# A change to a kernel

A Trainium2 kernel in raw Bass. Each change is traced through the code before it is run; then its result is given, and at the end why.

## The inputs

From the reference program:

~~~python
D_MODEL = 1024
BATCH = 1
SEQ = 256
DEPTH = 2
HEAD_DIM = 64
A_HEADS = 8
A_KV = 2
B_HEADS = 8
B_KV = 2
C_HEADS = 16
D_FF = 2816
GRID_W = 64
Q_BLOCK = 128
WINDOW = 128
NA_KH = 8
NA_KW = 16
ROPE_THETA = 10000.0
EPS = 1e-6
EVEN_IN = (A_HEADS + 2 * A_KV + B_HEADS + 2 * B_KV) * HEAD_DIM
EVEN_OUT = (A_HEADS + B_HEADS) * HEAD_DIM
ODD_IN = 3 * C_HEADS * HEAD_DIM
ODD_OUT = C_HEADS * HEAD_DIM
NEG_INF = -1e30
DEPTH_2 = 1
N_META = 16
BLK = 128
META_BLK = BLK
MLA_HEADS = 6
MLA_Q_RANK = 256
MLA_KV_RANK = 128
MLA_NOPE = 64
MLA_ROPE = 32
MLA_V = 64
DIFF_HEADS = 4
DIFF_QK = 32
DIFF_V = 2 * DIFF_QK
SWA_HEADS = 6
SWA_KV_HEADS = 2
SWA_HD = 64
REL_BUCKETS = 32
REL_MAX_DIST = 128
N_BIAS_HEADS = DIFF_HEADS + SWA_HEADS
D_FF_2 = -(-(8 * D_MODEL) // (3 * 256)) * 256
NEG_INF_2 = -1e30
D_IN = sum(IN_WIDTHS)
IN_OFFSETS = tuple(sum(IN_WIDTHS[:i + 1]) for i in range(len(IN_WIDTHS) - 1))
D_MIX = MLA_HEADS * MLA_V + DIFF_HEADS * DIFF_V + SWA_HEADS * SWA_HD
def setup_inputs(seed=0):
    out = dict(first_inputs(seed))
    for name, value in second_inputs(seed + 1).items():
        if name != "x":
            out[name + "_2"] = value
    return out
def setup_inputs(seed=0):
    import zlib
    import numpy as np
    out = dict(_drawn_inputs(seed))
    spreads = {}
    factors = {'a_q_norm': 5.744,
     'a_k_norm': 6.304,
     'b_sink': 8.0,
     'c_rel_bias': 2.761,
     'attn_norm_2': 3.943,
     'mla_q_norm_2': 8.0,
     'mla_kv_norm_2': 8.0,
     'diff_lambda_2': 64.0,
     'diff_subln_2': 39.177,
     'swa_sinks_2': 43.236,
     'ffn_norm_2': 4.041,
     'final_norm_2': 8.119}
    for name, (base, spread) in spreads.items():
        noise = np.random.default_rng([zlib.crc32(name.encode()), seed]).standard_normal(out[name].shape)
        drawn = base * np.exp(spread * noise) if base else spread * noise
        out[name] = __import__('jax').numpy.asarray(drawn.astype(out[name].dtype))
    for name, factor in factors.items():
        out[name] = (out[name] * factor).astype(out[name].dtype)
    return out
~~~

## The kernel

This version passes the check below. Parts that the changes do not touch are left out, as marked.

~~~python
import math
from contextlib import ExitStack
import numpy as np
import concourse.bass as bass
from concourse import mybir
F32 = mybir.dt.float32
F32R = mybir.dt.float32r
ACT = mybir.ActivationFunctionType
ALU = mybir.AluOpType
AX = mybir.AxisListType
P = 128
D = 1024
SEQ = 256
TT = SEQ // P
KT = D // P
FF = 2816
FT = FF // P
RING = 6
BLK = 1024
AHEAD = 5
# ... lines 21 to 25 left out
META = 16
# ... lines 27 to 42 left out
S_Q, S_K, S_V, S_KDUP, S_DO = 1824, 2400, 2976, 3360, 3616
# ... lines 44 to 77 left out
        "ident": np.eye(P), "cos1": tiles(c1), "sin1": tiles(s1),
# ... lines 79 to 82 left out
def constants():
    parts = constant_parts()
# ... lines 85 to 87 left out
CONST_AT = {}
# ... lines 89 to 93 left out
FIRST = [sum(n for _, n in STEPS[:i]) for i in range(len(STEPS))]
BLOCKS = sum(n for _, n in STEPS)
class Unit:
    def __init__(self, u, q, k, base, rows, bias=None, mask=None, sink=None, t=None, v=None,
                 out=None, diff=None):
        self.u, self.q, self.k, self.base, self.rows = u, q, k, base, rows
# ... lines 100 to 158 left out
def build(nc, a, out):
    ctx = ExitStack()
    with ctx:
        def sb(name, shape, dt=F32):
            return ctx.enter_context(nc.sbuf_tensor("sb_" + name, shape, dt))
        def sem(name):
            return ctx.enter_context(nc.semaphore(name))
        w_raw = sb("w_raw", [P, RING, BLK])
        w_hi = sb("w_hi", [P, RING, BLK], F32R)
# ... lines 168 to 174 stand in the diff
        qt = sb("qt", [P, 11, SEQ])
        kt = sb("kt", [P, 10, KEYS2])
        prob = sb("prob", [P, N_PB, TT, KEYS2])
# ... lines 178 to 181 left out
        ones = sb("ones", [P, P])[:, :]
        gain_last = sb("gain_last", [P, D])[:, :]
        gain_rows = sb("gain_rows", [9 * KT, P])[:, :]
        gain_t = sb("gain_t", [P, 10 * KT])[:, :]
# ... lines 186 to 195 left out
        gu = ctx.enter_context(nc.psum_tensor("gu", [P, 2, 2, 512], F32))
        y = ctx.enter_context(nc.psum_tensor("y", [P, 4, 512], F32))
        def const_of(name):
            at, w = CONST_AT[name]
# ... lines 200 to 202 left out
        ident = const_of("ident")
        flat = work[:, :, :].rearrange("p t c -> p (t c)")
        halves = flat[:, 0:1024].rearrange("p (b w c) -> p b w c", b=2, w=2)
        sums = flat[:, 1024:2048].rearrange("p (b w c) -> p b w c", b=2, w=2)
        tanhs = flat[:, 2048:2560].rearrange("p (b c) -> p b c", b=2)
        gated = flat[:, 2560:3072].rearrange("p (b c) -> p b c", b=2)
# ... lines 209 to 215 stand in the diff
        inner_sq = flat[:, 0:2048].rearrange("p (b c) -> p b c", b=4)
        diag6 = prob[:, 2, 0, 0:SEQ]
# ... lines 218 to 221 left out
        sq_sum, mean_sq, rstd = small[:, 0:24], small[:, 24:48], small[:, 48:72]
# ... lines 223 to 230 left out
        lam_prod = small[:, 352:416]
        q_gain, k_gain = head_gain[:, 0:HD], head_gain[:, HD:2 * HD]
# ... lines 233 to 244 stand in the diff
        half_copied, gu_summed, tanh_done, gated_ready = sem("half_copied"), sem("gu_summed"), sem("tanh_done"), sem("gated_ready")
        hidden_ready, hidden_hi, hidden_split = sem("hidden_ready"), sem("hidden_hi"), sem("hidden_split")
        y_first, dve_step, y_bank = sem("y_first"), sem("dve_step"), sem("y_bank")
        proj_ready, head_sums, head_rstd, prep_done = sem("proj_ready"), sem("head_sums"), sem("head_rstd"), sem("prep_done")
        meta_ready, job_done, job_copied = sem("meta_ready"), sem("job_done"), sem("job_copied")
        scores_ready, max_ready, exp_ready = sem("scores_ready"), sem("max_ready"), sem("exp_ready")
        probs_ready, probs_turned, probs_t_ready = sem("probs_ready"), sem("probs_turned"), sem("probs_t_ready")
# ... lines 252 to 258 stand in the diff
        NORMS = [0, 1, 2, 3, 4, 5, 7, 8]
        INDEX = {j: i for i, j in enumerate(NORMS)}
        GAIN_AT = {0: 0, 3: 1, 1: 2, 4: 3, 2: 4, 5: 5, 6: 6, 7: 8, 8: 7}
        GAIN_COL = {j: KT * (9 if j == 7 else at) for j, at in GAIN_AT.items()}
        FINAL, INNER, META_NORM = 9, 6, 10
        RSTD_COL = {j: 2 * i for j, i in INDEX.items()} | {FINAL: 16, INNER: 18, META_NORM: 20}
# ... lines 265 to 281 left out
        FFN_NORMS = [0, 2, 3, 5, 8]
        NORM_OF = {"even": 1, "odd": 4, "second": 7}
        BLOCKS_BEFORE = {1: FIRST[1], 2: FIRST[3], 3: FIRST[4], 4: FIRST[5], 5: FIRST[7], 6: FIRST[8], 7: FIRST[10]}
# ... lines 285 to 323 left out
        def _(sp):
# ... lines 325 to 329 left out
            def ffn_loads(n0, gate, up, down):
# ... lines 331 to 333 left out
                def columns(n, slot, f):
                    load(n, slot % RING, gate_v[:, :, bass.ds(f * P, P)], (KT, P))
                    load(n + 1, (slot + 1) % RING, up_v[:, :, bass.ds(f * P, P)], (KT, P))
                def rows(n, slot, f):
                    src = down[bass.ds(f * P, P), :].rearrange("p (k c) -> p k c", k=1)
                    load(n, slot % RING, src, (1, D))
                columns(n0, n0, 0)
                first = 0
                if n0 == 0:
                    columns(2, 2, 1)
                    rows(4, 4, 0)
# ... lines 345 to 359 stand in the diff
                for i in range(2):
                    if b < 16:
# ... lines 362 to 366 left out
                    sp.dma_start(dst, src).then_inc(bias_loaded[b % N_BT], 16)
            for t in range(TT):
                sp.dma_start(x_rows[:, t, :], a["x"][0, t * P:(t + 1) * P, :]).then_inc(x_loaded, 16)
# ... lines 370 to 391 left out
            for t in range(TT):
                sp.wait_ge(xn_ready, t + 1)
                sp.dma_start(out[0, t * P:(t + 1) * P, :], xn[:, t, :]).then_inc(stored, 16)
            sp.wait_ge(stored, 16 * TT)
        @block.gpsimd
        def _(pool):
            steps = [0]
            def chain(ins):
# ... lines 400 to 421 stand in the diff
                    r7, m7 = rstd[:, c:c + TT], mean_sq[:, c:c + TT]
                    chain(power(r6, mean_sq[:, RSTD_COL[INNER]:RSTD_COL[INNER] + TT]))
                    chain(nc.gpsimd.tensor_tensor(m7, m7, r6, ALU.mult))
                    chain(nc.gpsimd.tensor_tensor(m7, m7, r6, ALU.mult))
                    chain(nc.gpsimd.tensor_scalar(m7, m7, 1.0, EPS, ALU.mult, ALU.add))
                    chain(power(r7, m7))
                    nc.gpsimd.tensor_tensor(r7, r7, r6, ALU.mult).then_inc(rstd_ready, 1)
                    for t in range(TT):
                        ins = nc.gpsimd.tensor_scalar(diag6[:, t * P:(t + 1) * P], ident, r6[:, t:t + 1], None, ALU.mult)
# ... lines 431 to 443 stand in the diff
                power(rstd[0:rows, c:c + 1], mean_sq[0:rows, c:c + 1], rows).then_inc(sem_out, 1)
            def head_norm(count, c0, c1, width, rows=P):
                pool.wait_ge(head_sums, count)
                chain(nc.gpsimd.tensor_scalar(hmean[0:rows, c0:c1], hsum[0:rows, c0:c1], 1.0 / width, EPS, ALU.mult, ALU.add))
                nc.gpsimd.tensor_tensor(hrstd[0:rows, c0:c1], hmean[0:rows, c0:c1],
                                        minus_half[0:rows, :].broadcast_to([rows, c1 - c0]), ALU.pow).then_inc(head_rstd, 1)
# ... lines 450 to 483 left out
            def biases(b0, n):
                for b in range(b0, b0 + n):
# ... lines 486 to 489 left out
                        mask = table("causal" if b < 16 + DIFF_H else "window")
                    w = SEQ if b < 16 else KEYS2
                    tile = bias_t[:, b % N_BT, :, 0:w]
                    nc.gpsimd.tensor_tensor(tile, tile, mask, ALU.add).then_inc(bias_ready, 1)
            nc.gpsimd.memset(minus_half, -0.5)
            nc.gpsimd.memset(ones, 1.0)
            chain(nc.gpsimd.memset(meta_t[:, KT * 2 * META:].bitcast(F32), 0.0))
            for step in PLAN:
                if step[0] == "norm":
                    norm_rstd(step[1])
                if step == ("norm", 0):
# ... lines 501 to 503 left out
                if step == ("norm", 5):
                    pool.wait_ge(x_updated, 4 * 6)
# ... lines 506 to 533 left out
        def _(act):
            def split_hi(n, slot, loads, w=BLK, first=False):
                act.wait_ge(loaded[slot], 16 * loads)
                if not first:
                    act.wait_ge(block_used, n - RING + 1)
                nc.scalar.activation(w_hi[:, slot, 0:w], w_raw[:, slot, 0:w], ACT.Copy).then_inc(hi_done, 1)
            def split_any(n):
                if n < BLOCKS:
                    split_hi(n, n % RING, n // RING + 1, WIDTH_OF[n], n < RING)
            def norm(j):
# ... lines 544 to 551 stand in the diff
                        nc.scalar.activation(act_t[:, k, 0:SEQ], x[:, k, :], ACT.Copy, scale=gain_t[:, g + k:g + k + 1]).then_inc(h_hi, 1)
                    if j == 0 and b == 1:
                        split_any(0)
                        split_any(1)
                    if j > 0:
                        nc.scalar.activation(x_sq[:, b, :], x_bank(b), ACT.Square).then_inc(squares, 1)
                if j == 0:
                    split_any(2)
                    for b in range(4):
                        nc.scalar.activation(x_sq[:, b, :], x_bank(b), ACT.Square).then_inc(squares, 1)
# ... lines 562 to 571 left out
            def meta_to_hi():
                act.wait_ge(meta_turned, 1)
                nc.scalar.activation(meta_v[:, :, 0, :], y[:, 2, 0:KT * META].rearrange("p (k c) -> p k c", k=KT), ACT.Copy).then_inc(meta_hi, 1)
            def final_norm():
                for t in range(TT):
                    if t == 0:
                        act.wait_ge(y_first, 1)
                    else:
                        act.wait_ge(block_used, BLOCKS)
# ... lines 581 to 583 left out
            def copy_half(n, b, w):
                act.wait_ge(block_used, n + 1)
                nc.scalar.activation(halves[:, b, w, :], gu[:, b, w, SEQ:2 * SEQ], ACT.Copy).then_inc(half_copied, 1)
# ... lines 587 to 611 stand in the diff
                        tile = i * 2 + (tile0 + b)
                        def split(c):
                            uses = (n0 + 3 * b + c) // RING
                            split_hi(base + c, (n0 + 3 * b + c) % RING, i + (uses + 1))
# ... lines 616 to 618 left out
                        copy_half(base, b, 1)
                        split(6)
                        hidden_to_hi(tile, base - 2, b)
# ... lines 622 to 641 stand in the diff
                    act.wait_ge(job_done, j0 + j + 1)
                    src = y[0:rows, (j0 + j) % 4, 0:w]
                    if len(dst.shape) == 3:
                        src = src.rearrange("p (a c) -> p a c", a=dst.shape[1])
                    nc.scalar.activation(dst, src, ACT.Copy, scale=scale).then_inc(job_copied, 1)
# ... lines 647 to 689 left out
            def latent_copy(step):
# ... lines 691 to 697 left out
                else:
                    t = step - 3
                    rows, k_dst, v_dst = (P, wcol(t, S_K, 576), wcol(t, S_V, 384)) if t < 2 else (
# ... lines 701 to 708 left out
            def mix(kind, n0):
# ... lines 710 to 748 left out
                else:
                    at = (3, 4) if kind == "even" else (5, 7)
                    copy_jobs(kind, 0, at[0])
                    exp(units[0])
                    copy_jobs(kind, at[0], at[1])
# ... lines 754 to 774 stand in the diff
                if step[0] == "mix":
                    mix(step[2], FIRST[step[1]])
            final_norm()
        @block.vector
        def _(dve):
            steps = [0]
            def chain(ins):
                steps[0] += 1
                ins.then_inc(dve_step, 1)
                dve.wait_ge(dve_step, steps[0])
            def split_lo(n, slot, w=BLK):
                dve.wait_ge(hi_done, n + 1)
                nc.vector.tensor_tensor(w_lo[:, slot, 0:w], w_raw[:, slot, 0:w], w_hi[:, slot, 0:w].bitcast(F32),
                                        ALU.subtract).then_inc(lo_done, 1)
            def split_any(n):
                if n < BLOCKS:
# ... lines 791 to 798 stand in the diff
                if version == 0:
                    dve.wait_ge(x_turned, b + 1)
                    ins = nc.vector.tensor_copy(x_bank(b), y[:, b, :])
                else:
                    if b < 3:
                        dve.wait_ge(y_bank, 3 * (version - 1) + b + 1)
                    else:
                        dve.wait_ge(block_used, BLOCKS_BEFORE[version])
                    ins = nc.vector.scalar_tensor_tensor(out=x_bank(b), in0=y[:, b, :], scalar=scale, in1=x_bank(b), op0=ALU.mult, op1=ALU.add)
                ins.then_inc(x_updated, 1)
# ... lines 809 to 814 left out
            def boundary(j, scale):
# ... lines 816 to 827 left out
                to_x(i, 2, scale)
                to_lo(j, 1)
# ... lines 830 to 835 stand in the diff
                if j == 7:
                    c6 = RSTD_COL[INNER]
                    nc.vector.tensor_scalar(mean_sq[:, c6:c6 + TT], y[:, 0, 0:TT], 1.0 / D, EPS, ALU.mult, ALU.add)
# ... lines 839 to 841 left out
                ins.then_inc(mean_ready, 1)
# ... lines 843 to 850 left out
            def meta_norm():
                dve.wait_ge(meta_rstd, 1)
                c = RSTD_COL[META_NORM]
                nc.vector.scalar_tensor_tensor(out=meta_xn[0:META, :], in0=meta_x[0:META, :], scalar=rstd[0:META, c:c + 1],
                                               in1=gain_meta, op0=ALU.mult, op1=ALU.mult).then_inc(meta_xn_ready, 1)
# ... lines 856 to 859 left out
            def final_norm():
                for t in range(TT):
                    dve.wait_ge(out_rstd, t + 1)
                    c = RSTD_COL[FINAL] + t
                    nc.vector.scalar_tensor_tensor(out=xn[:, t, :], in0=y[:, 2 * t:2 * t + 2, :].rearrange("p h c -> p (h c)"),
                                                   scalar=rstd[:, c:c + 1], in1=gain_last, op0=ALU.mult, op1=ALU.mult).then_inc(xn_ready, 1)
# ... lines 866 to 871 stand in the diff
                dve.wait_ge(tanh_done, tile + 1)
                nc.vector.scalar_tensor_tensor(out=gated[:, b, :], in0=tanhs[:, b, :], scalar=1.0, in1=sums[:, b, 0, :],
                                               op0=ALU.add, op1=ALU.mult).then_inc(gated_ready, 1)
            def times_up(tile, b):
                dve.wait_ge(gated_ready, tile + 1)
# ... lines 877 to 907 stand in the diff
                for i in range(tiles):
                    nc.vector.tensor_tensor(tmp1[:, i], v[:, i], c4[:, i], ALU.mult)
# ... lines 910 to 948 left out
            def even_groups(n0):
                def split(g, c):
                    split_any(n0 + AHEAD + 4 * g + c)
# ... lines 952 to 997 left out
            def second_groups(n0):
                def split(g, c):
                    split_any(n0 + AHEAD + 4 * g + c)
# ... lines 1001 to 1155 left out
            for step in PLAN:
                if step[0] in ("ffn", "mix"):
                    next_n = FIRST[step[1] + (2 if step[0] == "mix" else 1)] + AHEAD if step[1] < 10 else BLOCKS
# ... lines 1159 to 1169 stand in the diff
                        split_any(next_n - 1)
                if step[0] == "ffn":
                    ffn(FIRST[step[1]], FT * step[2])
# ... lines 1173 to 1175 left out
                    scale = 1.0
            final_norm()
        @block.tensor
# ... lines 1179 to 1186 stand in the diff
                        k = 2 * b + c
# ... lines 1188 to 1195 stand in the diff
                            ins = nc.tensor.matmul(y[:, 0, s * TT + t:s * TT + t + 1], sq_acc[:, s, c * SEQ + t * P:c * SEQ + (t + 1) * P],
                                                   ones[:, 0:1], start=(c == 0), stop=(c == 1))
                ins.then_inc(sums_made, 1)
            def first_tile(n, j):
                i = INDEX[j]
                for k in range(KT):
                    pe.wait_ge(h_split, 8 * i + k + 1)
                    for w in range(2):
                        s = (n + w) % RING
                        if k == 0:
                            pe.wait_ge(lo_done, n + w + 1)
                        cols = slice(k * P, (k + 1) * P)
                        parts = [(w_hi, 2 * SEQ), (w_lo, SEQ)]
# ... lines 1209 to 1212 left out
                                                   start=(k == 0 and q == 0), stop=(k == KT - 1 and q == 1))
                        if k == KT - 1:
                            ins.then_inc(block_used, 1)
# ... lines 1216 to 1227 stand in the diff
                            parts.reverse()
                        for i, (part, width) in enumerate(parts):
# ... lines 1230 to 1236 stand in the diff
                    for c in range(2):
# ... lines 1238 to 1248 stand in the diff
                    tok = slice(t * P, (t + 1) * P)
# ... lines 1250 to 1258 stand in the diff
                    for h in range(2):
                        for c in range(4):
                            nc.tensor.matmul(y[:, 2 * t + h, c * P:(c + 1) * P], x[:, 4 * h + c, t * P:(t + 1) * P], ident,
# ... lines 1262 to 1277 stand in the diff
                if rows:
                    add_x()
# ... lines 1280 to 1295 stand in the diff
                    if g >= 2:
                        pe.wait_ge(proj_ready, g0 + g - 1)
                    if kind == "second" and g >= 2:
                        pe.wait_ge(meta_ready, g - 1)
                    for q in range(4):
# ... lines 1301 to 1304 left out
                        pe.wait_ge(lo_done, n + 1)
# ... lines 1306 to 1341 left out
            def latent(step):
# ... lines 1343 to 1360 left out
                if step >= 3:
                    t = step - 3
                    rows = P if t < 2 else META
# ... lines 1364 to 1367 left out
            def unit_scores(un):
# ... lines 1369 to 1374 left out
                rows = slice(un.base, un.base + un.rows)
# ... lines 1376 to 1380 left out
            def turn_probs(un):
# ... lines 1382 to 1385 left out
                for c in range(2 if width_of(un) == SEQ else 3):
                    n = P if c < 2 else META
                    for t in range(TT):
                        at = c * SEQ + t * P
# ... lines 1390 to 1470 left out
            def mix(kind, n0, j):
# ... lines 1472 to 1490 left out
                else:
                    pe.wait_ge(meta_ready, 4)
                    pe.wait_ge(diag6_ready, 1)
                    nc.tensor.matmul(gu[:, 1, 1, 0:SEQ], ones, diag6, start=True, stop=True).then_inc(row6_made, 1)
# ... lines 1495 to 1501 left out
                attention(units, sum(JOBS["swa" if kind == "second" else kind]))
                pe.wait_ge(out_split, PAIRS_AFTER[kind])
# ... lines 1504 to 1511 stand in the diff
                    j = step[1]
                if step[0] == "ffn":
# ... lines 1514 to 1535 left out
~~~

## The check

Each version is built for the chip and then run in the instruction-level simulator with its race detector on. The run must end, and the outputs must be finite and agree with the reference within bounds. A version can fail by a data race, a semaphore race, a deadlock, NaN or inf, wrong values, a read of memory that it has not written, or a refusal by the build. The simulator fills memory that was never written with NaN and refuses most reads of bytes that still belong to an earlier tile.

## Change 1, to the kernel above

~~~diff
--- before.py
+++ after.py
@@ -168,7 +168,7 @@
         w_lo = sb("w_lo", [P, RING, BLK], F32R)
         act_t = sb("act_t", [P, KT, 2 * SEQ], F32R)
         meta_t = sb("meta_t", [P, KT * 2 * META + P - 2 * META + META], F32R)
-        hid_t = sb("hid_t", [P, 2, 2, SEQ], F32R)
+        hid_t = sb("hid_t", [P, 3, 2, SEQ], F32R)
         x = sb("x", [P, KT, SEQ])
         work = sb("work", [P, TT, WORK])
         mwork = sb("mwork", [P, MWORK])
@@ -209,7 +209,6 @@
         hidden = flat[:, 3072:3584].rearrange("p (b c) -> p b c", b=2)
         xn = flat[:, 3584:3584 + TT * D].rearrange("p (t c) -> p t c", t=TT)
         x_sq = flat[:, 3584:5632].rearrange("p (b c) -> p b c", b=4)
-        rstd_diag = flat[:, 5632:5888]
         rstd_row = flat[:, 6016:6272]
         sq_acc = flat[:, 6272:7296].rearrange("p (b c) -> p b c", b=2)
         x_rows = bias_t[:, :, :, :].rearrange("p b t c -> p (b t c)")[:, 0:TT * D].rearrange("p (t c) -> p t c", t=TT)
@@ -233,12 +232,14 @@
         cq_gain, ckv_gain, sub_gain = head_gain[:, 128:384], head_gain[:, 384:512], head_gain[:, 512:576]
         loaded = [sem(f"loaded{i}") for i in range(RING)]
         gain_rows_loaded, gain_turned, gain_ready = sem("gain_rows_loaded"), sem("gain_turned"), sem("gain_ready")
+        gains_loaded = sem("gains_loaded")
         bias_loaded = [sem(f"bias_loaded{i}") for i in range(N_BT)]
         x_loaded, consts_loaded, stored, dist_stored = sem("x_loaded"), sem("consts_loaded"), sem("stored"), sem("dist_stored")
         hi_done, lo_done, block_used = sem("hi_done"), sem("lo_done"), sem("block_used")
         squares, pool_step, rstd_ready, xn_ready = sem("squares"), sem("pool_step"), sem("rstd_ready"), sem("xn_ready")
         x_turned, h_hi, h_split, x_updated = sem("x_turned"), sem("h_hi"), sem("h_split"), sem("x_updated")
-        inner_squares, sums_added, sums_made, mean_ready = sem("inner_squares"), sem("sums_added"), sem("sums_made"), sem("mean_ready")
+        inner_squares, inner_added = sem("inner_squares"), sem("inner_added")
+        sums_added, sums_made, mean_ready = sem("sums_added"), sem("sums_made"), sem("mean_ready")
         diag6_ready, row6_made, row6_copied, x_scaled = sem("diag6_ready"), sem("row6_made"), sem("row6_copied"), sem("x_scaled")
         meta_squares, meta_rstd, meta_xn_ready, meta_turned = sem("meta_squares"), sem("meta_rstd"), sem("meta_xn_ready"), sem("meta_turned")
         meta_hi, meta_split, out_squares, out_rstd = sem("meta_hi"), sem("meta_split"), sem("out_squares"), sem("out_rstd")
@@ -252,7 +253,7 @@
         pv_done, out_hi, out_split = sem("pv_done"), sem("out_hi"), sem("out_split")
         bias_ready, lam_sums, lam_exp, dist_done, dist_ready = sem("bias_ready"), sem("lam_sums"), sem("lam_exp"), sem("dist_done"), sem("dist_ready")
         tables_ready, diff_hi, diff_split = sem("tables_ready"), sem("diff_hi"), sem("diff_split")
-        diag_ready, row_made, row_copied, scaled = sem("diag_ready"), sem("row_made"), sem("row_copied"), sem("scaled")
+        row_made, row_copied, scaled = sem("row_made"), sem("row_copied"), sem("scaled")
         expanded, ident_loaded = sem("expanded"), sem("ident_loaded")
         diff_copied, latent_made = sem("diff_copied"), sem("latent_made")
         latent_copied, pool_kdup, latent_loaded = sem("latent_copied"), sem("pool_kdup"), sem("latent_loaded")
@@ -345,15 +346,19 @@
                     columns(5, 5, 2)
                     rows(7, 7, 1)
                     first = 1
-                with sp.Fori(first, FT // 2 - 1) as i:
+                with sp.Fori(first, FT // 2 - 2) as i:
                     n = i * 6 + (n0 + 2)
                     columns(n, n0 + 2, i * 2 + 1)
                     rows(n + 2, n0 + 4, i * 2)
                     columns(n + 3, n0 + 5, i * 2 + 2)
                     rows(n + 5, n0 + 7, i * 2 + 1)
-                columns(n0 + 3 * FT - 4, n0 + 3 * FT - 4, FT - 1)
-                rows(n0 + 3 * FT - 2, n0 + 3 * FT - 2, FT - 2)
-                rows(n0 + 3 * FT - 1, n0 + 3 * FT - 1, FT - 1)
+                n = n0 + 3 * FT
+                columns(n - 10, n - 10, FT - 3)
+                rows(n - 8, n - 8, FT - 4)
+                columns(n - 7, n - 7, FT - 2)
+                columns(n - 5, n - 5, FT - 1)
+                for f in (3, 2, 1):
+                    rows(n - f, n - f, FT - f)
             def load_bias(b):
                 if b >= N_BT:
                     sp.wait_ge(max_ready, LAST_OF_BIAS[b - N_BT] + 1)
@@ -400,22 +405,20 @@
                 steps[0] += 1
                 ins.then_inc(pool_step, 1)
                 pool.wait_ge(pool_step, steps[0])
-            def sum_squares(done, into, base):
-                nc_sq = [x_sq[:, b, :] for b in range(4)] if into == 0 else [inner_sq[:, b, :] for b in range(4)]
-                acc = sq_acc[:, into, :]
-                pool.wait_ge(done, base + 2)
-                chain(nc.gpsimd.tensor_tensor(acc, nc_sq[0], nc_sq[1], ALU.add))
-                pool.wait_ge(done, base + 3)
-                chain(nc.gpsimd.tensor_tensor(acc, acc, nc_sq[2], ALU.add))
-                pool.wait_ge(done, base + 4)
-                nc.gpsimd.tensor_tensor(acc, acc, nc_sq[3], ALU.add).then_inc(sums_added, 1)
+            def sum_inner_squares():
+                acc = sq_acc[:, 1, :]
+                pool.wait_ge(inner_squares, 2)
+                chain(nc.gpsimd.tensor_tensor(acc, inner_sq[:, 0, :], inner_sq[:, 1, :], ALU.add))
+                pool.wait_ge(inner_squares, 3)
+                chain(nc.gpsimd.tensor_tensor(acc, acc, inner_sq[:, 2, :], ALU.add))
+                pool.wait_ge(inner_squares, 4)
+                nc.gpsimd.tensor_tensor(acc, acc, inner_sq[:, 3, :], ALU.add).then_inc(inner_added, 1)
             def power(dst, src, rows=P):
                 return nc.gpsimd.tensor_tensor(dst, src, minus_half[0:rows, :].broadcast_to([rows, src.shape[1]]), ALU.pow)
             def norm_rstd(j):
                 i, c = INDEX[j], RSTD_COL[j]
-                sum_squares(squares, 0, 4 * i)
                 if j == 7:
-                    sum_squares(inner_squares, 1, 0)
+                    sum_inner_squares()
                 pool.wait_ge(mean_ready, i + 1)
                 if j == 7:
                     r6 = rstd[:, RSTD_COL[INNER]:RSTD_COL[INNER] + TT]
@@ -431,13 +434,6 @@
                     ins.then_inc(diag6_ready, 1)
                     return
                 power(rstd[:, c:c + TT], mean_sq[:, c:c + TT]).then_inc(rstd_ready, 1)
-                if j in FFN_NORMS:
-                    if j == 0:
-                        pool.wait_ge(ident_loaded, 16)
-                    pool.wait_ge(rstd_ready, i + 1)
-                    for t in range(TT):
-                        ins = nc.gpsimd.tensor_scalar(rstd_diag[:, t * P:(t + 1) * P], ident, rstd[:, c + t:c + t + 1], None, ALU.mult)
-                    ins.then_inc(diag_ready, 1)
             def rows_rstd(done, count, rows, c, sem_out):
                 pool.wait_ge(done, count)
                 chain(nc.gpsimd.tensor_scalar(mean_sq[0:rows, c:c + 1], sq_sum[0:rows, c:c + 1], 1.0 / D, EPS, ALU.mult, ALU.add))
@@ -544,8 +540,8 @@
                 i, g = INDEX[j], GAIN_COL[j]
                 if j == 0:
                     act.wait_ge(gain_ready, 1)
-                if j == 7:
-                    act.wait_ge(gain_ready, 2)
+                if j == 1:
+                    act.wait_ge(gain_ready, 3)
                 for b in range(4):
                     act.wait_ge(x_updated, 4 * i + b + 1)
                     for k in (2 * b, 2 * b + 1):
@@ -587,25 +583,29 @@
             def tanh(tile, b):
                 act.wait_ge(scaled, tile * 2 + 1)
                 nc.scalar.activation(tanhs[:, b, :], sums[:, b, 0, :], ACT.Tanh, scale=0.5).then_inc(tanh_done, 1)
-            def hidden_to_hi(tile, n_free, b):
+            def hidden_to_hi(tile, n_free, b, h=None):
                 act.wait_ge(hidden_ready, tile + 1)
                 if n_free is not None:
                     act.wait_ge(block_used, n_free + 1)
-                nc.scalar.activation(hid_t[:, b, 0, :], hidden[:, b, :], ACT.Copy).then_inc(hidden_hi, 1)
+                nc.scalar.activation(hid_t[:, b if h is None else h, 0, :], hidden[:, b, :], ACT.Copy).then_inc(hidden_hi, 1)
             def ffn(n0, tile0):
-                for f in (0, 1):
-                    n = n0 + 3 * f
-                    n_gate, n_up = (n, n + 1) if f == 0 else (n - 1, n)
-                    copy_half(n_gate, f, 0)
-                    if f == 0:
-                        act.wait_ge(row_made, tile0 // FT + 1)
-                        nc.scalar.activation(rstd_row, y[:, 0, 0:SEQ], ACT.Copy).then_inc(row_copied, 1)
-                    split_any(n + 5)
-                    tanh(tile0 + f, f)
-                    copy_half(n_up, f, 1)
-                    split_any(n + 6)
-                    hidden_to_hi(tile0 + f, None, f)
-                    split_any(n + 7)
+                copy_half(n0, 0, 0)
+                copy_half(n0 + 1, 0, 1)
+                split_any(n0 + 5)
+                act.wait_ge(row_made, tile0 // FT + 1)
+                nc.scalar.activation(rstd_row, y[:, 0, 0:SEQ], ACT.Copy).then_inc(row_copied, 1)
+                tanh(tile0, 0)
+                hidden_to_hi(tile0, None, 0)
+                split_any(n0 + 6)
+                split_any(n0 + 7)
+                n = n0 + 3
+                copy_half(n - 1, 1, 0)
+                split_any(n + 5)
+                tanh(tile0 + 1, 1)
+                copy_half(n, 1, 1)
+                split_any(n + 6)
+                hidden_to_hi(tile0 + 1, None, 1)
+                split_any(n + 7)
                 with act.Fori(1, FT // 2 - 1) as i:
                     for b in (0, 1):
                         base = i * 6 + (n0 + 3 * b)
@@ -622,20 +622,19 @@
                         split(7)
                 if tile0 == 0:
                     meta_square()
-                for f in (FT - 2, FT - 1):
-                    n = n0 + 3 * f
-                    copy_half(n - 1, f % 2, 0)
-                    if f < FT - 1:
-                        split_any(n + 5)
-                    tanh(tile0 + f, f % 2)
-                    if f == FT - 1:
-                        split_any(n + 5)
-                    copy_half(n, f % 2, 1)
-                    if f < FT - 1:
-                        split_any(n + 6)
-                    hidden_to_hi(tile0 + f, n - 2, f % 2)
-                    for c in (7,) if f < FT - 1 else (6, 7):
-                        split_any(n + c)
+                n = n0 + 3 * FT
+                copy_half(n - 7, 0, 0)
+                split_any(n - 1)
+                tanh(tile0 + FT - 2, 0)
+                copy_half(n - 6, 0, 1)
+                split_any(n)
+                hidden_to_hi(tile0 + FT - 2, n - 8, 0)
+                split_any(n + 1)
+                copy_half(n - 5, 1, 0)
+                tanh(tile0 + FT - 1, 1)
+                copy_half(n - 4, 1, 1)
+                hidden_to_hi(tile0 + FT - 1, None, 1, 2)
+                split_any(n + 2)
             def copy_jobs(kind, first=0, end=None):
                 j0, _ = JOBS[kind]
                 for j, (_, rows, w, dst, scale) in list(enumerate(jobs_of(kind)))[first:end]:
@@ -754,21 +753,25 @@
                     exp(units[1])
                     copy_jobs(kind, at[1])
                 attention(units)
-                for k in range(KT):
+                for k in range(KT - 2):
                     split_any(n)
                     n += 1
             WIDTH_OF = widths()
             meta_v = meta_t[:, 0:KT * 2 * META].rearrange("p (k s c) -> p k s c", k=KT, s=2)
+            act.dma_start(gain_rows[0:2 * KT, :], a["ffn1_norm"].rearrange("l (k p) -> (l k) p", p=P)).then_inc(gain_rows_loaded, 16)
             act.dma_start(const[:, 0:P], a["const"][:, 0:P]).then_inc(ident_loaded, 16)
-            for at, name in enumerate(("ffn1_norm", "mix_norm", "ffn2_norm")):
-                act.dma_start(gain_rows[2 * KT * at:2 * KT * (at + 1), :], a[name].rearrange("l (k p) -> (l k) p", p=P)).then_inc(gain_rows_loaded, 16)
+            for at, name in ((1, "mix_norm"), (2, "ffn2_norm")):
+                act.dma_start(gain_rows[2 * KT * at:2 * KT * (at + 1), :], a[name].rearrange("l (k p) -> (l k) p", p=P)).then_inc(gains_loaded, 16)
             for at, src in ((6, a["final_norm"]), (7, a["ffn_norm_2"][0]), (8, a["attn_norm_2"][0])):
-                act.dma_start(gain_rows[KT * at:KT * (at + 1), :], src.rearrange("(k p) -> k p", p=P)).then_inc(gain_rows_loaded, 16)
+                act.dma_start(gain_rows[KT * at:KT * (at + 1), :], src.rearrange("(k p) -> k p", p=P)).then_inc(gains_loaded, 16)
             for step in PLAN:
                 if step[0] == "norm":
                     norm(step[1])
                     if step[1] == 0:
                         for n in range(3, AHEAD):
+                            split_any(n)
+                    else:
+                        for n in range(BLOCKS_BEFORE[INDEX[step[1]]] + AHEAD - 2, BLOCKS_BEFORE[INDEX[step[1]]] + AHEAD):
                             split_any(n)
                 if step[0] == "ffn":
                     ffn(FIRST[step[1]], FT * step[2])
@@ -791,8 +794,11 @@
                     split_lo(n, n % RING, WIDTH_OF[n])
             def gain_columns():
                 dve.wait_ge(gain_turned, 1)
-                nc.vector.tensor_copy(gain_t[:, 0:9 * KT], gu[:, 1, 1, 0:9 * KT]).then_inc(gain_ready, 1)
-                dve.wait_ge(gain_ready, 1)
+                nc.vector.tensor_copy(gain_t[:, 0:2 * KT], gu[:, 1, 1, 0:2 * KT]).then_inc(gain_ready, 1)
+            def other_gains():
+                dve.wait_ge(gain_turned, 2)
+                nc.vector.tensor_copy(gain_t[:, 2 * KT:9 * KT], y[:, 3, 2 * KT:9 * KT]).then_inc(gain_ready, 1)
+                dve.wait_ge(gain_ready, 2)
                 g6, g7 = KT * GAIN_AT[6], KT * GAIN_AT[7]
                 nc.vector.tensor_tensor(gain_t[:, 9 * KT:10 * KT], gain_t[:, g6:g6 + KT], gain_t[:, g7:g7 + KT], ALU.mult).then_inc(gain_ready, 1)
             def to_x(version, b, scale):
@@ -830,6 +836,14 @@
                 to_x(i, 3, scale)
                 to_lo(j, 2)
                 to_lo(j, 3)
+            def add_squares(j):
+                i, acc = INDEX[j], sq_acc[:, 0, :]
+                dve.wait_ge(squares, 4 * i + 2)
+                chain(nc.vector.tensor_tensor(acc, x_sq[:, 0, :], x_sq[:, 1, :], ALU.add))
+                dve.wait_ge(squares, 4 * i + 3)
+                chain(nc.vector.tensor_tensor(acc, acc, x_sq[:, 2, :], ALU.add))
+                dve.wait_ge(squares, 4 * i + 4)
+                nc.vector.tensor_tensor(acc, acc, x_sq[:, 3, :], ALU.add).then_inc(sums_added, 1)
             def mean_of(j):
                 dve.wait_ge(sums_made, INDEX[j] + 1)
                 c = RSTD_COL[j]
@@ -866,6 +880,7 @@
             def add_half(tile, b, w):
                 dve.wait_ge(half_copied, tile * 2 + (w + 1))
                 nc.vector.tensor_tensor(sums[:, b, w, :], gu[:, b, w, 0:SEQ], halves[:, b, w, :], ALU.add).then_inc(gu_summed, 1)
+            def over_rms_of(tile, b, w):
                 dve.wait_ge(gu_summed, tile * 2 + (w + 1))
                 nc.vector.tensor_tensor(sums[:, b, w, :], sums[:, b, w, :], rstd_row, ALU.mult).then_inc(scaled, 1)
             def gate(tile, b):
@@ -877,31 +892,51 @@
                 dve.wait_ge(scaled, tile * 2 + 2)
                 nc.vector.scalar_tensor_tensor(out=hidden[:, b, :], in0=gated[:, b, :], scalar=0.5, in1=sums[:, b, 1, :],
                                                op0=ALU.mult, op1=ALU.mult).then_inc(hidden_ready, 1)
-            def hidden_to_lo(tile, b):
+            def hidden_to_lo(tile, b, h=None):
                 dve.wait_ge(hidden_hi, tile + 1)
-                nc.vector.tensor_tensor(hid_t[:, b, 1, :], hidden[:, b, :], hid_t[:, b, 0, :].bitcast(F32),
+                h = b if h is None else h
+                nc.vector.tensor_tensor(hid_t[:, h, 1, :], hidden[:, b, :], hid_t[:, h, 0, :].bitcast(F32),
                                         ALU.subtract).then_inc(hidden_split, 1)
             def ffn(n0, tile0):
-                def period(tile, b, split, last=False):
+                def period(tile, b, split):
                     add_half(tile, b, 0)
-                    if not last:
-                        split(5)
+                    over_rms_of(tile, b, 0)
+                    split(5)
                     gate(tile, b)
                     add_half(tile, b, 1)
+                    over_rms_of(tile, b, 1)
                     times_up(tile, b)
-                    if not last:
-                        split(6)
+                    split(6)
                     hidden_to_lo(tile, b)
-                    split(5 if last else 7)
+                    split(7)
+                add_half(tile0, 0, 0)
+                add_half(tile0, 0, 1)
+                split_lo(n0 + 5, (n0 + 5) % RING)
                 dve.wait_ge(row_copied, tile0 // FT + 1)
-                with dve.Fori(0, FT // 2 - 1) as i:
+                over_rms_of(tile0, 0, 0)
+                over_rms_of(tile0, 0, 1)
+                gate(tile0, 0)
+                times_up(tile0, 0)
+                hidden_to_lo(tile0, 0)
+                split_lo(n0 + 6, (n0 + 6) % RING)
+                split_lo(n0 + 7, (n0 + 7) % RING)
+                period(tile0 + 1, 1, lambda c: split_lo(n0 + 3 + c, (n0 + 3 + c) % RING))
+                with dve.Fori(1, FT // 2 - 1) as i:
                     for b in (0, 1):
                         period(i * 2 + (tile0 + b), b,
                                lambda c: split_lo(i * 6 + (n0 + 3 * b + c), (n0 + 3 * b + c) % RING))
                 if tile0 == 0:
                     meta_norm()
-                for f in (FT - 2, FT - 1):
-                    period(tile0 + f, f % 2, lambda c: split_any(n0 + 3 * f + c), f == FT - 1)
+                period(tile0 + FT - 2, 0, lambda c: split_any(n0 + 3 * (FT - 2) + c))
+                tile = tile0 + FT - 1
+                add_half(tile, 1, 0)
+                over_rms_of(tile, 1, 0)
+                gate(tile, 1)
+                add_half(tile, 1, 1)
+                over_rms_of(tile, 1, 1)
+                times_up(tile, 1)
+                hidden_to_lo(tile, 1, 2)
+                split_any(n0 + 3 * FT + 2)
             def rope(v, cos, sin, half, outs, tmp1, tmp2):
                 rows, tiles, heads, w = v.shape
                 c4 = cos[:, :, None, :].broadcast_to([rows, tiles, heads, w])
@@ -1159,11 +1194,14 @@
                 if step[0] == "norm":
                     j = step[1]
                     boundary(j, scale)
+                    add_squares(j)
                     if j == 0:
                         for n in range(2, AHEAD):
                             split_lo(n, n)
                     else:
                         split_any(next_n - 2)
+                    if j == 0:
+                        other_gains()
                     if j in FFN_NORMS:
                         mean_of(j)
                     if j > 0:
@@ -1179,8 +1217,8 @@
         def _(pe):
             def first_transposes():
                 pe.wait_ge(ident_loaded, 16)
-                pe.wait_ge(gain_rows_loaded, 16 * 6)
-                nc.tensor.transpose(gu[:, 1, 1, 0:9 * KT], gain_rows[:, :], ident[0:9 * KT, 0:9 * KT]).then_inc(gain_turned, 1)
+                pe.wait_ge(gain_rows_loaded, 16)
+                nc.tensor.transpose(gu[:, 1, 1, 0:2 * KT], gain_rows[0:2 * KT, :], ident[0:2 * KT, 0:2 * KT]).then_inc(gain_turned, 1)
                 pe.wait_ge(x_loaded, 16 * TT)
                 for b in range(4):
                     for c in range(2):
@@ -1188,8 +1226,14 @@
                         for t in range(TT):
                             ins = nc.tensor.transpose(y[:, b, c * SEQ + t * P:c * SEQ + (t + 1) * P], x_rows[:, t, k * P:(k + 1) * P], ident)
                     ins.then_inc(x_turned, 1)
+            def other_gains():
+                pe.wait_ge(gains_loaded, 16 * 5)
+                pe.wait_ge(x_updated, 4)
+                nc.tensor.transpose(y[:, 3, 0:9 * KT], gain_rows[:, :], ident[0:9 * KT, 0:9 * KT]).then_inc(gain_turned, 1)
             def column_sums(j):
-                pe.wait_ge(sums_added, INDEX[j] + (1 if INDEX[j] < INDEX[7] else 2))
+                pe.wait_ge(sums_added, INDEX[j] + 1)
+                if j == 7:
+                    pe.wait_ge(inner_added, 1)
                 for s in range(2 if j == 7 else 1):
                     for t in range(TT):
                         for c in range(2):
@@ -1216,12 +1260,12 @@
             def gate_up(n, slot, tile, b, between=None):
                 for w in range(2):
                     s = (slot + w) % RING
-                    if w == 1 and between:
-                        between()
                     pe.wait_ge(lo_done, n + w + 1)
                     if not isinstance(tile, int) or tile >= 2:
                         pe.wait_ge(gu_summed, tile * 2 + (w - 3))
                     for k in range(KT):
+                        if between and (w, k) == (0, KT - 2):
+                            between()
                         cols = slice(k * P, (k + 1) * P)
                         parts = [(w_hi, 2 * SEQ), (w_lo, SEQ)]
                         if k == KT - 1:
@@ -1230,7 +1274,7 @@
                             ins = nc.tensor.matmul(gu[:, b, w, 0:width], part[:, s, cols], act_t[:, k, 0:width],
                                                    start=(k == 0 and i == 0), stop=(k == KT - 1 and i == 1))
                     ins.then_inc(block_used, 1)
-            def cols_block(n, slot, rhs_hi, rhs_lo, first, last):
+            def cols_block(n, slot, rhs_hi, rhs_lo, first):
                 s = slot % RING
                 pe.wait_ge(lo_done, n + 1)
                 for b in range(4):
@@ -1238,11 +1282,45 @@
                         cols = slice((2 * b + c) * P, (2 * b + c + 1) * P)
                         for i, (part, rhs) in enumerate(((w_hi, rhs_hi), (w_hi, rhs_lo), (w_lo, rhs_hi))):
                             ins = nc.tensor.matmul(y[:, b, c * SEQ:(c + 1) * SEQ], part[:, s, cols], rhs,
-                                                   start=(first and c == 0 and i == 0), stop=(last and i == 2), skip_group_check=True)
+                                                   start=(first and c == 0 and i == 0), stop=False, skip_group_check=True)
+                ins.then_inc(block_used, 1)
+            def last_cols(n, parts, order, done):
+                waited = []
+                for f, b in order:
+                    rhs_hi, rhs_lo = parts[f]
+                    s = (n + f) % RING
+                    if f not in waited:
+                        done(f)
+                        pe.wait_ge(lo_done, n + f + 1)
+                        waited.append(f)
+                    last = f == len(parts) - 1
+                    for c in range(2):
+                        cols = slice((2 * b + c) * P, (2 * b + c + 1) * P)
+                        for i, (part, rhs) in enumerate(((w_hi, rhs_hi), (w_hi, rhs_lo), (w_lo, rhs_hi))):
+                            ins = nc.tensor.matmul(y[:, b, c * SEQ:(c + 1) * SEQ], part[:, s, cols], rhs,
+                                                   start=False, stop=(last and i == 2), skip_group_check=True)
                     if last and b < 3:
                         ins.then_inc(y_bank, 1)
-                ins.then_inc(block_used, 1)
-            def rows_block(n, slot, lhs_hi, lhs_lo, last):
+                    if b == 3:
+                        ins.then_inc(block_used, 1)
+            def last_rows(n, parts, done):
+                for t in range(TT):
+                    tok = slice(t * P, (t + 1) * P)
+                    for f, (lhs_hi, lhs_lo) in enumerate(parts):
+                        s = (n + f) % RING
+                        if t == 0:
+                            done(f)
+                            pe.wait_ge(lo_done, n + f + 1)
+                        last = f == len(parts) - 1
+                        for i, (lhs, part) in enumerate(((lhs_hi, w_hi), (lhs_hi, w_lo), (lhs_lo, w_hi))):
+                            for h in range(2):
+                                ins = nc.tensor.matmul(y[:, 2 * t + h, :], lhs[:, tok], part[:, s, h * 512:(h + 1) * 512],
+                                                       start=False, stop=(last and i == 2), skip_group_check=True)
+                        if t == 0 and last:
+                            ins.then_inc(y_first, 1)
+                        if t == TT - 1:
+                            ins.then_inc(block_used, 1)
+            def rows_block(n, slot, lhs_hi, lhs_lo):
                 s = slot % RING
                 pe.wait_ge(lo_done, n + 1)
                 for t in range(TT):
@@ -1250,9 +1328,7 @@
                     for i, (lhs, part) in enumerate(((lhs_hi, w_hi), (lhs_hi, w_lo), (lhs_lo, w_hi))):
                         for h in range(2):
                             ins = nc.tensor.matmul(y[:, 2 * t + h, :], lhs[:, tok], part[:, s, h * 512:(h + 1) * 512],
-                                                   start=False, stop=(last and i == 2), skip_group_check=True)
-                    if last and t == 0:
-                        ins.then_inc(y_first, 1)
+                                                   start=False, stop=False, skip_group_check=True)
                 ins.then_inc(block_used, 1)
             def add_x():
                 for t in range(TT):
@@ -1262,16 +1338,22 @@
                                              start=(c == 0), stop=False, skip_group_check=True)
             def ffn(n0, tile0, j):
                 rows = j == 8
-                def down(n, slot, tile, b, first=False, last=False):
+                def down(n, slot, tile, b, first=False):
                     pe.wait_ge(hidden_split, tile + 1)
                     if rows:
-                        rows_block(n, slot, hid_t[:, b, 0, :], hid_t[:, b, 1, :], last)
+                        rows_block(n, slot, hid_t[:, b, 0, :], hid_t[:, b, 1, :])
                     else:
-                        cols_block(n, slot, hid_t[:, b, 0, :], hid_t[:, b, 1, :], first, last)
+                        cols_block(n, slot, hid_t[:, b, 0, :], hid_t[:, b, 1, :], first)
                 def rstd_to_row():
-                    pe.wait_ge(diag_ready, tile0 // FT + 1)
-                    nc.tensor.matmul(y[:, 0, 0:SEQ], ones, rstd_diag, start=True, stop=True).then_inc(row_made, 1)
+                    c = RSTD_COL[j]
+                    pe.wait_ge(rstd_ready, INDEX[j] + 1)
+                    for t in range(TT):
+                        ins = nc.tensor.matmul(y[:, 0, t * P:(t + 1) * P], rstd[:, c + t:c + t + 1].broadcast_to([P, P]), ident,
+                                               start=True, stop=True)
+                    ins.then_inc(row_made, 1)
                 first_tile(n0, j)
+                if j == 0:
+                    other_gains()
                 column_sums(j)
                 gate_up(n0 + 2, n0 + 2, tile0 + 1, 1, rstd_to_row)
                 pe.wait_ge(row_copied, tile0 // FT + 1)
@@ -1280,16 +1362,23 @@
                 down(n0 + 4, n0 + 4, tile0, 0, first=True)
                 gate_up(n0 + 5, n0 + 5, tile0 + 2, 0)
                 down(n0 + 7, n0 + 7, tile0 + 1, 1)
-                with pe.Fori(1, FT // 2 - 1) as i:
+                with pe.Fori(1, FT // 2 - 2) as i:
                     n, tile = i * 6 + (n0 + 2), i * 2 + tile0
                     gate_up(n, n0 + 2, tile + 1, 1)
                     down(n + 2, n0 + 4, tile, 0)
                     gate_up(n + 3, n0 + 5, tile + 2, 0)
                     down(n + 5, n0 + 7, tile + 1, 1)
-                n = n0 + 3 * FT - 4
-                gate_up(n, n, tile0 + FT - 1, 1)
-                down(n + 2, n + 2, tile0 + FT - 2, 0)
-                down(n + 3, n + 3, tile0 + FT - 1, 1, last=True)
+                n = n0 + 3 * FT
+                gate_up(n - 10, n - 10, tile0 + FT - 3, 1)
+                down(n - 8, n - 8, tile0 + FT - 4, 0)
+                gate_up(n - 7, n - 7, tile0 + FT - 2, 0)
+                gate_up(n - 5, n - 5, tile0 + FT - 1, 1)
+                parts = [(hid_t[:, h, 0, :], hid_t[:, h, 1, :]) for h in (1, 0, 2)]
+                done = lambda f: pe.wait_ge(hidden_split, tile0 + FT - 3 + f + 1)
+                if rows:
+                    last_rows(n - 3, parts, done)
+                else:
+                    last_cols(n - 3, parts, [(0, 0), (1, 0), (0, 1), (1, 1), (2, 0), (2, 1)] + [(f, b) for b in (2, 3) for f in range(3)], done)
             def project(kind, n0, j):
                 _, groups, _, _, g0 = MIX[kind]
                 for g, (c0, w) in enumerate(groups):
@@ -1504,8 +1593,10 @@
                 if kind == "second":
                     pe.wait_ge(diff_split, 2)
                 n = n0 + 4 * len(groups)
-                for k in range(KT):
-                    cols_block(n + k, n + k, act_t[:, k, 0:SEQ], act_t[:, k, SEQ:], k == 0, k == KT - 1)
+                for k in range(KT - 2):
+                    cols_block(n + k, n + k, act_t[:, k, 0:SEQ], act_t[:, k, SEQ:], k == 0)
+                last_cols(n + KT - 2, [(act_t[:, k, 0:SEQ], act_t[:, k, SEQ:]) for k in (KT - 2, KT - 1)],
+                          [(f, b) for b in range(4) for f in range(2)], lambda f: None)
             first_transposes()
             for step in PLAN:
                 if step[0] == "norm":
~~~

### Trace

1. The hunks, in order.
   - `hid_t` gains a third slot (+2048 B per partition); `rstd_diag` goes.
   - New semaphores `gains_loaded` and `inner_added`; `diag_ready` goes.
   - - SP: the FFN loads of blocks 61..63 are reordered.
   - Pool: the main square sum and the diagonal go; the inner sum stays.
   - ACT: `norm` waits for `gain_ready` 3 at j == 1. The FFN head and tail are rewritten, the mix splits six blocks, and each later norm splits two.
   - DVE: split gain copies, `add_squares`, `over_rms_of`, new FFN head and tail.
   - PE: `other_gains` in y bank 3, the row made from broadcast `rstd`, `last_cols` and `last_rows`, `between` moved, shorter loop.

2. Load order, with offsets from n0 and 3·FT = 66. The SP loop now ends at i=8, block 55. Then `columns` gives 56,57 (tile 19), `rows` 58 (tile 18), `columns` 59,60 (tile 20) and 61,62 (tile 21), and `rows` 63,64,65 (tiles 19,20,21). PE's last trip, i=8, does gate 50 (tile 17), down 52 (16), gate 53 (18), down 55 (17). Next come gate 56 (19), down 58 (18), gates 59 and 61, then parts 63..65 on slots `(1, 0, 2)`. Tiles 19, 20, 21 were put in slots 1, 0, 2. Tile and block agree everywhere.

3. Do the ACT and DVE splits stay in block order?
   - Head: both split 5, 6, 7 for tile 0 and 8, 9, 10 for tile 1.
   - Loop: the last trip, tile 19, has base 57 and splits 62, 63, 64.
   - Tail: ACT splits 65, 66, 67, 68. DVE's tile 20 splits 65..67 and its tail 68.
   - Norm: ACT splits the next FIRST+3 and +4, which are 69 and 70. DVE splits `next_n - 2` and later `next_n - 1`, the same pair.
   `INDEX` maps norms 1,2,3,4,5,7,8 to 1..7, all keys of `BLOCKS_BEFORE`. The mix drops two ACT splits and the norm gives them back. The mix's starting `n` is left out; the old total of eight fits this.

4. Can the tail deadlock? Split 67 waits for `block_used` 62, so gate 61 must run. That gate waits for `gu_summed` 2·21-3 = 39 (tile 19, half 0) and `lo_done` 62, both earlier. Split 68 waits for 63, gate 62, which needs `gu_summed` 40. Part 65 needs split 65, which needs only block 59 used. Splits 69 and 70 need blocks 63 and 64 used; ACT reaches them after `x_updated`, whose last bank waits for the whole step. No cycle closes.

5. Are the hidden slots free? Tile 19 has base 57 and waits for block 55, which read slot 1. Tile 20 waits for `n - 8` = 58, the reader of slot 0. Tile 21 takes slot 2, last read in the previous FFN. ACT has since passed the norm, whose bank 3 waits for that step's `block_used`. The unguarded writes of tiles 0 and 1 close the same way. `done(f)` waits for `hidden_split` tile0+20, 21, 22, matching tiles 19, 20, 21.

6. `last_cols` counters. For three parts, b=0 and b=1 finish with f=2 before banks 2 and 3. `y_bank` gets b=0,1,2, three per step, as `to_x` counts. `block_used` rises at (0,3), (1,3), (2,3), in block order. No bank is written after its `y_bank` increment. `start=False` continues sums opened earlier, and every half's final matmul stops.
   In the mix the operands are `act_t` 6 and 7. ACT overwrites k=2b and 2b+1 after bank b, while PE still reads 6 and 7. Those two are overwritten only after bank 3, whose `to_x` waits for `BLOCKS_BEFORE`. The overlap is safe.

7. `last_rows`: t=0 ends with `y_first` after the f=2 matmul on h=1, and banks 0,1 are finished. t=1 raises `block_used` three times, and the ACT final norm waits for `BLOCKS`. `add_x` opened the banks with `start`. This closes.

8. Gains. One DMA feeds `gain_rows_loaded`; two plus three feed `gains_loaded`, waited for at 80. The first transpose reads rows 0..15, loaded. The second reads 72 rows: 0..15, 16..47, 48..71, all waited for. Bank 3 held the x transposes; `x_updated` 4 says DVE has read them. DVE copies columns 16..71, waits for `gain_ready` 2 and multiplies columns 48..55 by 64..71. The third increment frees ACT at j == 1. Columns 0..7 serve j=0. The removed DVE wait after the first copy is replaced through ACT: `h_hi` follows `gain_ready` 1, and `h_split` and PE follow `h_hi`. Tile 0's first down write to bank 3 waits for `hidden_split`, later on DVE than the waited copy.

9. Could `other_gains` block? DVE waits for `gain_turned` 2 after splitting 2..4. PE reaches it after `first_tile`, needing `h_split` 8 and `lo_done` 2, already given by `boundary`. PE's later `column_sums` needs `sums_added` 1, issued before. No cycle.

10. `add_squares`: DVE waits for `squares` 4i+2, +3, +4 and chains the in-place adds. PE waits for `INDEX[j] + 1`, one increment per norm now. The inner sum has its own `inner_added`, waited for at j=7. ACT's visible squares need only x banks that `boundary` has updated. ACT's splits 3 and 4 at j=0 follow its squares. `add_squares` rewrites `sq_acc[0]` only in the next norm, after `sums_made` of this one. The lines that make `inner_squares` are left out, but only Pool waits for them in the printed sum.

11. The row. `rstd[:, c+t]` broadcast to [P,P] is the stationary operand and `ident` the moving one. Output [m,n] is the sum over k of rstd[k]·ident[k,n], so rstd[n] on every partition. Both operands are fp32 in SBUF, partitions come from dim 0, and the free step is 0. The Trainium skill's SBUF page ("An operand's partitions come from dim 0 alone") requires a one-row step in dim 0 only. The second `start=True` in bank 0 clears bits, not data, by the PSUM page, and t=0 needs no more adding. `rstd_ready` follows `mean_ready`, which follows DVE's read of bank 0. The other bank, `gu[:, 1, 0]`, keeps its bits, so moving `between` inside that group is harmless.

12. The FFN head. ACT copies halves 0 and 1 after blocks n0 and n0+1, both from `first_tile`. DVE's sums give `gu_summed` 1, 2, and scaling gives `scaled` 1, 2. Tanh waits for 1, and `times_up` for 2. The row needs Pool and the earlier DVE `mean_of`, not DVE's new split 5. ACT's split 5 waits only for its `loaded` semaphore and, except at n0 = 0, for `block_used` n0. PE's wait for `row_copied` precedes the down projection over bank 0. Halves and sums lie in flat 0..2047, away from `x_sq` at 3584 and `sq_acc` at 6272.

13. Space: `hid_t` grows by 2 KiB; the total cannot be formed, since widths are left out. Pool's dropped `ident_loaded` wait is covered for `diag6`, because `mean_ready` descends from PE, which waited for it.

14. No fault was found. The riskiest new access is the interleaved mix read of `act_t` 6 and 7 during the next norm's writes, closed by `dve.wait_ge(block_used, BLOCKS_BEFORE[version])`. What remains is unseen space and left-out lines. The forecast is a pass.

Verdict before the run: it passes the check (chance of passing: 83 in 100).

### Result

The version failed with a data race.

~~~text
RaceCondition: Single-core race (core 0)
READ(sb_ones) without proper synchronization with prior op WRITE(sb_ones) which is Pool instruction #6, but this READ is only synchronized with Pool instructions through #4.
Prior Instruction I-715 :  PL Memset out=[dt.float32@sb_ones_set:[[128, 128], [1, 128]]] mode=Const constant=1065353216 
Current Instruction I-4728 :  PE Matmult wait:S[sums_added]>=1 out=[dt.float32@y_set:[[2048, 128], [1, 1]]] in=[dt.float32@sb_ones_set:[[128, 128], [1, 1]], dt.float32@sb_work_set+6272:[[7744, 128], [1, 128]]] start_tensor_calc=True stop_tensor_calc=False tile_size=(128, 128) tile_position=(0, 0) 
~~~

## Trying a fix

The read is PE's matmul in `column_sums`, I-4728, carrying the wait `sums_added` >= 1 and taking `ones[:, 0:1]`. The write is `nc.gpsimd.memset(ones, 1.0)`, Pool instruction #6; PE is ordered only after Pool #4. Before the change Pool raised `sums_added` in `sum_squares`, after its memsets, so that wait also covered `ones`. Change 1 moved the increment to DVE's `add_squares`, which waits for ACT's `squares` alone. PE meets Pool's `rstd_ready` only later, in `rstd_to_row`. A repair must give PE an edge from the memset before the first column sum. Waiting for `rstd_ready` there would deadlock, since it depends on these sums. A semaphore on the memset itself is the direct edge. The printed `row6_made` matmul, which also reads `ones`, already waits for Pool's `diag6_ready`.

~~~diff
--- before.py
+++ after.py
@@ -233,5 +233,5 @@
         loaded = [sem(f"loaded{i}") for i in range(RING)]
         gain_rows_loaded, gain_turned, gain_ready = sem("gain_rows_loaded"), sem("gain_turned"), sem("gain_ready")
-        gains_loaded = sem("gains_loaded")
+        gains_loaded, ones_ready = sem("gains_loaded"), sem("ones_ready")
         bias_loaded = [sem(f"bias_loaded{i}") for i in range(N_BT)]
         x_loaded, consts_loaded, stored, dist_stored = sem("x_loaded"), sem("consts_loaded"), sem("stored"), sem("dist_stored")
@@ -489,5 +489,5 @@
                     nc.gpsimd.tensor_tensor(tile, tile, mask, ALU.add).then_inc(bias_ready, 1)
             nc.gpsimd.memset(minus_half, -0.5)
-            nc.gpsimd.memset(ones, 1.0)
+            nc.gpsimd.memset(ones, 1.0).then_inc(ones_ready, 1)
             chain(nc.gpsimd.memset(meta_t[:, KT * 2 * META:].bitcast(F32), 0.0))
             for step in PLAN:
@@ -1232,4 +1232,6 @@
                 nc.tensor.transpose(y[:, 3, 0:9 * KT], gain_rows[:, :], ident[0:9 * KT, 0:9 * KT]).then_inc(gain_turned, 1)
             def column_sums(j):
+                if j == 0:
+                    pe.wait_ge(ones_ready, 1)
                 pe.wait_ge(sums_added, INDEX[j] + 1)
                 if j == 7:
~~~

The memset now raises `ones_ready` once, and PE waits for that one count before its first read of `ones`; later reads on PE follow in its order. Pool's memset is among its first instructions, before any wait on PE is printed, so no cycle should arise. The cost is one more semaphore. The remaining risk is another ordering that ran through Pool's former square sum, notably over the reused columns of `work`, in lines left out. Chance of passing: 77 in 100.

The patched version passed the check.

The run confirms that the `ones_ready` edge removes the race and that no other fault shows in the simulator; the patched version was not run on a chip. The patch cures the fault: the increment sits on the writer, and PE waits once, at `j == 0`. It gives up no part of the change, and the printed lines show no second place to mend. "`squares` alone" is inexact: `chain` in `add_squares` also waits for DVE's own `dve_step`.

## Why change 1 failed

The deciding rule is from the Trainium skill ("Trainium Architecture — The Big Picture"): engines run in parallel and are ordered only through semaphores, and unsynchronized access to the same memory is a hazard. Before the change, the chained wait on the later `meta_t` memset and then `sum_squares` on Pool protected the read. A chip has no order here either. A read that comes before the memset takes whatever the bytes held, so the column sums can be wrong.

The trace in hindsight. Step 10 stopped short. It said that PE waits for `INDEX[j] + 1`, which holds, but of the matmul's operands it checked only `sq_acc`; step 9 had likewise noted only that `column_sums` needs `sums_added` 1. The matmul's other operand, `ones[:, 0:1]`, was never traced to its writer. Two printed lines would have shown the gap: the bare `nc.gpsimd.memset(ones, 1.0)`, and the new `.then_inc(sums_added, 1)` issued on `nc.vector`.

Step 13 followed only one wait dropped from Pool, `ident_loaded`. It did not ask what the removed `sum_squares` had been publishing for Pool. Step 11 rightly described the row's new operands, broadcast `rstd` and `ident`, which replace `ones` and `rstd_diag`. `column_sums` was the first reader of `ones` among the printed PE lines both before and after the change, and no step asked what orders that read. Step 14 therefore ranked an `act_t` overlap as the riskiest access and missed this one, which the patched version orders with a wait of its own. Its statement that only unseen space and left-out lines remained was false, since the lines that decide this race are printed.

To carry over. When a semaphore's increment moves to another engine, list every buffer that the waiter reads or writes after it, constants set once at the start included. Where an earlier access by the old engine, or one that the old engine had waited for, conflicts with the waiter's access, find a wait that still orders the two.
